# A change to a kernel

A Trainium2 kernel in Tile. Each change is traced through the code before it is run; then its result is given, and at the end why.

## The inputs

From the reference program:

~~~python
D_MODEL = 2048
BATCH = 1
SEQ = 256
DEPTH = 1
HEAD_DIM = 128
N_HEADS = 4
BRANCH_WIDTH = N_HEADS * HEAD_DIM
N_BRANCHES = 4
DIFF_DIM = HEAD_DIM // 2
IDX_HEADS = 16
IDX_DIM = 64
TOPK_MAX = 256
DILATED_CONFIGS = ((128, 1), (512, 4), (2048, 16))
N_BUCKETS = 32
MAX_DISTANCE = 2048
BLOCK_Q = 128
RMS_EPS = 1e-6
N_BIAS_HEADS = 3 * N_HEADS
QKV_COLS = 3 * BRANCH_WIDTH
IN_SIZES = (N_BRANCHES * BRANCH_WIDTH, N_BRANCHES * D_MODEL, QKV_COLS, IDX_HEADS * IDX_DIM,
            IDX_DIM, IDX_HEADS, QKV_COLS, N_HEADS, QKV_COLS, QKV_COLS)
IN_OFFSETS = tuple(int(o) for o in np.cumsum(IN_SIZES)[:-1])
N_IN = int(sum(IN_SIZES))
MIX_WIDTH = D_MODEL
GROUP_WIDTH = MIX_WIDTH // 4
N_HEADS_PER_MIXER = GROUP_WIDTH // HEAD_DIM
CHUNK = 128
SHORT_CONV = 3
CONFORMER_CONV = 31
POOL_WINDOWS = (2, 4, 8, 16)
POOL_GROUP = GROUP_WIDTH // len(POOL_WINDOWS)
D_FF = ((8 * D_MODEL // 3 + 255) // 256) * 256
PLE_DIM = 256
EPS = 1e-6
A_COLS = 2 * GROUP_WIDTH
def setup_inputs(seed=0):
    out = dict(first_inputs(seed))
    for name, value in second_inputs(seed + 1).items():
        if name != "x":
            out[name + "_2"] = value
    return out
def setup_inputs(seed=0):
    import zlib
    import numpy as np
    out = dict(_drawn_inputs(seed))
    spreads = {}
    factors = {'diff_lk1': 5.892,
     'diff_lq2': 6.225,
     'diff_subln_w': 3.534,
     'sgu_ln_g_2': 6.134,
     'sgu_ln_b_2': 33.152,
     'sgu_b_2': 4.474,
     'cf_conv_b_2': 5.005,
     'cf_ln_g_2': 3.726,
     'cf_ln_b_2': 8.0,
     'norm_ple_g_2': 34.9,
     'pool_scale_2': 3.158,
     'norm_ffn_g_2': 3.449}
    for name, (base, spread) in spreads.items():
        noise = np.random.default_rng([zlib.crc32(name.encode()), seed]).standard_normal(out[name].shape)
        drawn = base * np.exp(spread * noise) if base else spread * noise
        out[name] = jnp.asarray(drawn.astype(out[name].dtype))
    for name, factor in factors.items():
        out[name] = (out[name] * factor).astype(out[name].dtype)
    return out
~~~

## The kernel

This version passes the check below. Parts that the changes do not touch are left out, as marked.

~~~python
import math
from contextlib import ExitStack
import numpy as np
import concourse.bass as bass
import concourse.tile as tile
from concourse import mybir
F32 = mybir.dt.float32
F32R = mybir.dt.float32r
AF = mybir.ActivationFunctionType
ALU = mybir.AluOpType
AX = mybir.AxisListType
PSUM = bass.MemoryType.PSUM
DRAM = bass.MemoryType.DRAM
P = 128
T = 256
D = 2048
KD = D // P
NB = 4
BW = 512
FF = 5632
CH = 512
# ... lines 22 to 29 left out
NHL = 3
# ... lines 31 to 34 left out
def shape_constants():
# ... lines 36 to 47 left out
    mult = ((d <= 128).astype(int) + ((d % 4 == 0) & (d <= 512)) + ((d % 16 == 0) & (d <= 2048))) * (dist >= 0)
# ... lines 49 to 61 left out
    for g, w in enumerate(POOL_WINDOWS):
# ... lines 63 to 78 left out
NCOL = sum(n for _, n in COLS)
# ... lines 80 to 84 left out
def layouts(inputs):
    cols = np.concatenate([np.asarray(inputs[n]).reshape(-1, P) for n, _ in COLS]).T
# ... lines 87 to 104 left out
    def step(self):
        if not self.done:
            try:
                next(self.gen)
            except StopIteration:
                self.done = True
    def finish(self):
        while not self.done:
            self.step()
FFN_PLAN = dict(
# ... lines 115 to 120 stand in the diff
    order=("P1", "r0", "r1", "P5", "bl", "P6", "P3", "P7", "l0", "Q4", "l1", "P2", "br"),
    sums=(("b11", "b12", "r1", "after"), ("b12", "b22", "r1", "after"), ("b11", "b22", "bl", "before"), ("b11", "b21", "P3", "before")),
    ends=("P3", "l1"),
    late=("P2", "P5", "Q4", "bl"),
)
class Load:
    def __init__(self, src, nk, ncols):
        self.src, self.nk, self.ncols = src, nk, ncols
        self.v = None
    def flat(self):
        return self.v.rearrange("p k n -> p (k n)")
class Unit:
    def __init__(self, src, nk, ncols, fn, load=None):
        self.nk, self.ncols, self.fn = nk, ncols, fn
        self.load = load or Load(src, nk, ncols)
        self.loads = [] if src is None else [self.load]
# ... lines 137 to 139 left out
        self.before, self.after = [], []
        self.late = False
class Kernel:
# ... lines 143 to 147 left out
    def add(self, gen, slow=False, name=None):
        lane = self.slow if slow else self.fast
        t = Task(gen, lane)
        lane.append(t)
        if name is not None:
            self.named[name] = t
        return t
# ... lines 155 to 164 left out
    def need(self, name):
        t = self.named[name]
        while not t.done:
            f = t.lane[0]
            f.finish()
            t.lane.remove(f)
    def gemm(self, w, kts, lhs, evac, fresh=None, need=None, sizes=(4,), add=True, bank=None):
        groups, i = [], 0
        while i < len(kts):
            size = sizes[min(len(groups), len(sizes) - 1)]
            groups.append(kts[i : i + size])
            i += size
        st, units = {}, []
        for gi, g in enumerate(groups):
            r, o = divmod(g[0][0], 4)
            src = w[r][:, o * CH : (o + len(g)) * CH].rearrange("p (k n) -> p k n", n=CH)
            def fn(hi, lo, gi=gi, g=g):
                if gi == 0 and fresh is not None:
                    fresh()
                if need is not None:
                    self.need(need(gi))
                if gi == 0:
                    st["ps"] = [bank() if bank else self.mm() for _ in range(2)]
                    st["lhs"] = lhs()
                last = gi == len(groups) - 1
                for i, (_, lk) in enumerate(g):
                    for m in range(2):
                        self.product(st["ps"][m], st["lhs"], lk, m, hi[:, i, :], lo[:, i, :], gi == 0 and i == 0, last and i == len(g) - 1)
                if last:
                    evac(st["ps"])
            units.append(Unit(src, len(g), CH, fn))
        if add:
            self.units += units
        return units
    def product(self, ps, lhs, k, m, hi, lo, first, last):
        nc, (xh, xl), ts = self.nc, lhs, slice(m * P, m * P + P)
# ... lines 201 to 203 left out
    def plan_loads(self):
        items = self.units
        for i, u in enumerate(items):
            for x in u.loads:
                x.need, x.unit = i, u
            u.load.last = i
            for pair in u.before + u.after:
                for x in pair:
                    x.last = i
        windows = [(items.index(u) + NHL - 1, items.index(v)) for u, v in self.windows]
        free = [-1] * (NRAW + NWIDE)
        loads = [x for u in items for x in u.loads]
        for x in loads:
            x.slot = min(range(NRAW), key=lambda n: free[n])
            x.after = free[x.slot]
            for u, v in windows:
                if u < x.need and x.last < v:
                    n = min(range(NRAW, NRAW + NWIDE), key=lambda n: free[n])
                    if max(free[n], u) < x.after:
                        x.slot, x.after = n, max(free[n], u)
            assert x.after < x.need
            free[x.slot] = x.last
        return loads
    def run_units(self):
        nc, total = self.nc, len(self.units)
        loads, hl = self.plan_loads(), {}
        def fetch(j):
            while loads and loads[0].after <= j:
                x = loads.pop(0)
                pool = self.pw if x.slot < NRAW else self.pS
# ... lines 234 to 236 left out
                for n in x.unit.parts if x.unit.load is x else [x.nk]:
                    first = x.unit is self.units[0]
                    if x.unit.load is x and not first:
                        x.unit.beside(k, k + n)
                    nc.sync.dma_start(out=x.v[:, k : k + n, :], in_=x.src[:, k : k + n, :])
# ... lines 242 to 244 left out
        def plus(pairs):
            for x, y in pairs:
                nc.vector.tensor_tensor(out=x.flat(), in0=x.flat(), in1=y.flat(), op=ALU.add)
        fetch(-1)
        for j in range(total + NHL - 1):
            q = j - (NHL - 1)
            late = j < total and self.units[j].late
            if late:
                self.units[q].fn(*hl.pop(q))
            if j < total:
# ... lines 255 to 258 left out
                plus(u.before)
                vv = u.load.flat()
                k = 0
                for n in u.parts:
                    u.pre(k, k + n)
                    o = slice(k * u.ncols, (k + n) * u.ncols)
                    nc.scalar.copy(out=hi[:, o], in_=vv[:, o])
                    nc.vector.tensor_tensor(out=lo[:, o], in0=vv[:, o], in1=hi[:, o].bitcast(F32), op=ALU.subtract)
                    k += n
                plus(u.after)
                hl[j] = [x[:, :c].rearrange("p (k n) -> p k n", k=u.nk) for x in (hi, lo)]
            if q >= 0:
                if not late:
# ... lines 272 to 278 stand in the diff
        b11, b12, b21, b22 = (Load(src(w, r), 4, CH) for r in range(2) for w in (wl, wr))
        def product(key, x, hi, lo, first):
            xh, xl = x
            for k in range(4):
                for i, (x_, w_) in enumerate(((xh, lo), (xh, hi), (xl, hi))):
                    nc.tensor.matmul(
                        st[key], x_[:, k, :], w_[:, k, :], start=first and k + i == 0, stop=k == 3 and i == 2, skip_group_check=True
                    )
        def bank(key):
            st[key] = self.mm()
        def keep(key, src, scale):
            st[key] = self.pS.tile([P, CH], F32, tag="sn", name="sn", bufs=4)
            nc.scalar.activation(out=st[key], in_=st[src], func=AF.Copy, scale=scale)
# ... lines 292 to 297 stand in the diff
            nc.scalar.copy(out=st["b"], in_=st["a"])
        def p5(hi, lo):
            if need is not None:
                self.need(need)
            bank("c")
            product("c", forms()["F5"], hi, lo, True)
            keep("s5", "c", 1.0)
        def p6(hi, lo):
            product("b", forms()["F6"], hi, lo, False)
            keep("s2", "b", -1.0)
        def p7(hi, lo):
            product("b", forms()["F7"], hi, lo, False)
            bank("d")
            nc.scalar.activation(out=st["d"], in_=st["b"], func=AF.Copy, scale=-1.0)
        def left_done():
            st["left"] = st.get("left", 0) + 1
            if st["left"] == 4:
                evac_l((st["a"], st["b"]))
        def q4(hi, lo):
            product("b", block(1, 1), hi, lo, False)
            left_done()
        def p2(hi, lo):
            product("a", block(1, 0), hi, lo, False)
# ... lines 321 to 326 stand in the diff
                    then()
            return Unit(src(w, r), 4, CH, fn)
        form = lambda load, fn: Unit(None, 4, CH, fn, load)
        it = {
            "P1": form(b11, p1),
            "P5": form(b11, p5),
            "P3": form(b22, lambda hi, lo: product("c", forms()["F3"], hi, lo, False)),
            "P6": form(b11, p6),
            "P2": form(b21, p2),
            "P7": form(b12, p7),
            "l0": rest(wl, 2, "ab", left_done),
            "l1": rest(wl, 3, "ab", left_done),
            "Q4": form(b11, q4),
        }
        it["r0"], it["r1"] = rest(wr, 2, "cd"), rest(wr, 3, "cd")
        ends = [lambda: evac_r(0, st["c"], st["s2"]), lambda: evac_r(1, st["d"], st["s5"])]
        return it, ends, dict(b11=b11, b12=b12, b21=b21, b22=b22)
    def weave(self, pairs, plan, more=None):
        def then(u, f):
            fn = u.fn
            def both(hi, lo):
                fn(hi, lo)
# ... lines 349 to 355 stand in the diff
            own.update(old)
            seq = [own[k] for k in plan["order"]]
            for x, y, k, when in plan["sums"]:
                u = own[k]
                (u.before if when == "before" else u.after).append((ld[x], ld[y]))
            for key, x in ld.items():
                for u in seq:
                    if u.load is x or any(x in p for p in u.before + u.after):
                        if u.load is x:
                            u.loads.insert(0, x)
                        else:
                            u.loads.append(x)
                        break
            for k in plan["late"]:
                own[k].late = True
            for k, f in zip(plan["ends"], ends):
                then(own[k], f)
            self.units += seq
            old, ends = {k: it[k] for k in ("r0", "r1")}, after
        self.units += [old["r0"], old["r1"]]
        for f in ends:
            then(old["r1"], f)
    def forms_of(self, lhs, out):
        nc = self.nc
        hi, lo = lhs
        f = self.pS.tile([P, 4, 2, 4, P], F32R, tag="forms", name="forms")
        for n, key in enumerate(("F5", "F6", "F3", "F7")):
            out[key] = (f[:, n, 0], f[:, n, 1])
        for k in (0, 2):
            x = []
            for r in range(2):
                t = self.pS.tile([P, CH], F32, tag="sn", name="fx", bufs=4).rearrange("p (k t) -> p k t", k=2)
                ks = slice(4 * r + k, 4 * r + k + 2)
                nc.vector.tensor_tensor(out=t, in0=hi[:, ks, :].bitcast(F32), in1=lo[:, ks, :].bitcast(F32), op=ALU.add)
                x.append(t)
            s = [self.pS.tile([P, CH], F32, tag="sn", name="fs", bufs=4).rearrange("p (f k t) -> p f k t", f=2, k=2) for _ in range(2)]
            s5, s6, s3, s7 = s[0][:, 0], s[0][:, 1], s[1][:, 0], s[1][:, 1]
            a11, a21, a12, a22 = x[0][:, :, 0:P], x[0][:, :, P:T], x[1][:, :, 0:P], x[1][:, :, P:T]
            sub = lambda o, p, q: nc.vector.tensor_tensor(out=o, in0=p, in1=q, op=ALU.subtract)
            sub(s5, a21, a22)
            sub(s7, a11, a21)
            sub(s6, s5, a11)
            nc.vector.tensor_tensor(out=s3, in0=s6, in1=a12, op=ALU.add)
            for src, key in ((s5, "F5"), (s7, "F7"), (s6, "F6"), (s3, "F3")):
                h, l = (y[:, k : k + 2, :] for y in out[key])
# ... lines 401 to 410 stand in the diff
        nc = self.nc
        k = s.shape[-1]
        nc.gpsimd.tensor_scalar(out=out, in0=s, scalar1=1.0 / n, scalar2=EPS, op0=ALU.mult, op1=ALU.add)
        nc.gpsimd.tensor_tensor(out=out, in0=out, in1=self.mhalf[:, :k], op=ALU.pow)
    def split_ps(self, dst, k0, bank, n, scale=None):
        nc = self.nc
        hi, lo = dst
        if scale is None:
            h = hi[:, k0 : k0 + n, :].rearrange("p k t -> p (k t)")
            l = lo[:, k0 : k0 + n, :].rearrange("p k t -> p (k t)")
            nc.scalar.copy(out=h, in_=bank[:, : n * T])
            nc.vector.tensor_tensor(out=l, in0=bank[:, : n * T], in1=h.bitcast(F32), op=ALU.subtract)
            return
        for i in range(n):
            b = bank[:, i * T : (i + 1) * T]
            nc.scalar.activation(out=hi[:, k0 + i, :], in_=b, func=AF.Copy, scale=scale(k0 + i))
            nc.vector.scalar_tensor_tensor(
                out=lo[:, k0 + i, :], in0=b, scalar=scale(k0 + i), in1=hi[:, k0 + i, :].bitcast(F32), op0=ALU.mult, op1=ALU.subtract
            )
    def split_sb(self, dst, k0, src, n):
        nc = self.nc
        hi, lo = dst
        h, l = hi[:, k0 : k0 + n, :], lo[:, k0 : k0 + n, :]
        nc.scalar.copy(out=h, in_=src)
        nc.vector.tensor_tensor(out=l, in0=src, in1=h.bitcast(F32), op=ALU.subtract)
    def turn(self, src, nblk, k0, dst, scale=None):
        for b0 in range(0, nblk, 2):
            bank = self.bank()
            for i in range(2):
                for m in range(2):
                    self.transpose(bank[:, i * T + m * P : i * T + m * P + P], src(m)[:, (b0 + i) * P : (b0 + i + 1) * P])
            self.split_ps(dst, k0 + b0, bank, 2, scale)
    def turn_plain(self, src, dst):
        nc = self.nc
        for b0 in (0, 2):
            bank = self.bank()
            for i in range(2):
                for m in range(2):
                    self.transpose(bank[:, i * T + m * P : i * T + m * P + P], src[:, m, (b0 + i) * P : (b0 + i + 1) * P])
            v = bank.rearrange("p (i t) -> p i t", i=2)
            if b0 == 0:
                nc.scalar.copy(out=dst[:, b0 : b0 + 2, :], in_=v)
            else:
                nc.vector.tensor_copy(out=dst[:, b0 : b0 + 2, :], in_=v)
    def build(self):
        tc, nc, a = self.tc, self.nc, self.a
        with ExitStack() as es:
            es.enter_context(tc.manual_schedule())
            pc = es.enter_context(tc.tile_pool(name="pc", bufs=1))
            self.pw = es.enter_context(tc.tile_pool(name="pw", bufs=3))
            self.pA = es.enter_context(tc.tile_pool(name="pA", bufs=1))
# ... lines 462 to 470 stand in the diff
            self.left1 = ExitStack()
            self.p1 = self.left1.enter_context(tc.tile_pool(name="p1", bufs=1))
            self.right = ExitStack()
            self.mhalf = pc.tile([P, 8], F32, name="mhalf")
            nc.gpsimd.memset(self.mhalf, -0.5)
            self.stat = self.pst.tile([P, 64], F32, name="stat")
            self.rs = self.pst.tile([P, 32], F32, name="rs")
            nc.scalar.copy(out=self.stat[:, 0:8], in_=self.mhalf)
            self.cols = pc.tile([P, NCOL], F32, name="cols")
# ... lines 480 to 494 left out
            for _ in range(6):
# ... lines 496 to 503 left out
    def mm(self):
        self.nmm += self.five
        pool = self.psX if self.five and self.nmm % 5 == 0 else self.psM
        return pool.tile([P, CH], F32, tag="mm", name="mm")
    def to_five(self):
        self.five, self.nmm = True, 0
    def start(self):
# ... lines 511 to 517 left out
        def split(k0, k1):
            for k in range(k0, k1):
                nc.scalar.activation(out=hi[:, k, :], in_=raw[:, k, :], func=AF.Copy, scale=gain(k))
                nc.vector.scalar_tensor_tensor(
                    out=lo[:, k, :], in0=raw[:, k, :], scalar=gain(k), in1=hi[:, k, :].bitcast(F32), op0=ALU.mult, op1=ALU.subtract
                )
        k = 0
        for parts, u in zip(START, self.units):
            u.parts = parts
            u.beside = lambda k0, k1, k=k: load(k + k0, k + k1)
            u.pre = lambda k0, k1, k=k: split(k + k0, k + k1)
# ... lines 529 to 531 left out
        def stats():
            for _ in range(n - 4):
                yield
            part = p1.tile([P, 3, T], F32, name="part")
            for i, (k0, k1) in enumerate(((0, 6), (6, 12), (12, 16))):
                sq = p1.tile([P, 4, 384], F32, tag=("L", "C", "eT")[i], name="sq", bufs=1).rearrange("p s u -> p (s u)")[:, : (k1 - k0) * T]
                nc.scalar.activation(out=sq, in_=raw[:, k0:k1, :].rearrange("p k t -> p (k t)"), func=AF.Square)
                nc.vector.tensor_reduce(out=part[:, i, :], in_=sq.rearrange("p (k t) -> p t k", t=T), axis=AX.X, op=ALU.add)
# ... lines 540 to 542 left out
            for m in range(2):
                for i in range(3):
                    nc.tensor.matmul(bank[:, m : m + 1], part[:, i, m * P : m * P + P], self.ones, start=i == 0, stop=i == 2)
            nc.vector.tensor_copy(out=self.stat[:, 8:10], in_=bank[:, 0:2])
            self.rpow(self.rs[:, 0:2], self.stat[:, 8:10], D)
        self.add(stats(), name="stats")
    def r0(self, m):
        return self.rs[:, m : m + 1]
    def bias_setup(self):
# ... lines 552 to 566 left out
        def gen():
            for _ in range(len(START) + 1):
# ... lines 569 to 578 left out
            for g in range(3):
                src = bass.AP(tensor=base.tensor, offset=base.offset + g * 1536 + 127, ap=[[12 * 384 - 1, P], [384, 4], [1, T]])
                nc.gpsimd.dma_start(out=self.bias[:, g * 4 : g * 4 + 4, :], in_=src)
            nc.gpsimd.dma_start(out=self.upper, in_=a["c_upper"])
            nc.gpsimd.dma_start(out=self.bf, in_=a["fox_b_f"].to_broadcast([P, 4]))
            for i, n in enumerate(("diff_lq1", "diff_lk1", "diff_lq2", "diff_lk2")):
                nc.gpsimd.dma_start(out=self.lamv[:, i, :], in_=a[n].to_broadcast([P, 64]))
            nc.gpsimd.dma_start(out=self.subln, in_=a["diff_subln_w"].to_broadcast([P, P]))
        self.add(gen(), slow=True)
    def softmax4(self, q, k, scale, bias0, bias1, op):
# ... lines 589 to 592 left out
        b0 = self.bank()
        for s in range(4):
            nc.tensor.matmul(b0[:, s * P : s * P + P], q(s)[:, 0:P], k(s)[:, 0:P], start=True, stop=True)
        for i, (bi, sl) in enumerate(bias0):
            o = L[:, sl, 0:P]
            nc.vector.scalar_tensor_tensor(out=o, in0=b0.rearrange("p (s u) -> p s u", s=4)[:, sl], scalar=scale, in1=bi, op0=ALU.mult, op1=op)
        for h in range(2):
# ... lines 600 to 603 left out
            nc.vector.scalar_tensor_tensor(
                out=L[:, 2 * h : 2 * h + 2, P:], in0=b1.rearrange("p (s u) -> p s u", s=2), scalar=scale, in1=bias1(h), op0=ALU.mult, op1=op
# ... lines 606 to 614 left out
    def weigh(self, slots, v, vh, out):
# ... lines 616 to 618 left out
        for j in range(3):
            bank = self.bank()
            for i, s in enumerate(slots):
                self.transpose(bank[:, i * P : i * P + P], L[:, s, j * P : j * P + P])
            w = n * P
            dst = eT[:, j, :n, :].rearrange("p s t -> p (s t)")
            if j == 1:
                nc.vector.tensor_copy(out=dst, in_=bank[:, :w])
            else:
                nc.scalar.copy(out=dst, in_=bank[:, :w])
        yield
        for m in range(2):
            bank = self.bank()
            for i, h in enumerate(vh):
# ... lines 633 to 648 left out
    def first_block_units(self):
# ... lines 650 to 659 left out
        def after_stats(evac):
            def gen(ps):
                evac(ps)
                yield from ()
            return lambda ps: self.add(gen(ps))
        def tok_evac(then):
            def evac(ps):
                self.need("stats")
                t = p1.tile([P, 2, CH], F32, tag="tok", name="tok", bufs=2)
                for m in range(2):
                    nc.scalar.activation(out=t[:, m, :], in_=ps[m], func=AF.Copy, scale=self.r0(m))
                then(t)
            return evac
        def v_evac(key):
            def evac(ps):
                t = p1.tile([P, 2, CH], F32, tag="v", name="v", bufs=2)
                for m in range(2):
                    nc.scalar.activation(out=t[:, m, :], in_=ps[m], func=AF.Copy, scale=self.r0(m))
                st[key] = t
                self.add(self.attend[key](), slow=True, name=key)
# ... lines 680 to 689 left out
        self.gemm(w(C_IQ), kx, xl, after_stats(tok_evac(iq_then(0))), sizes=[sum(p) for p in START])
        self.gemm(w(C_IQ + CH), kx, xl, tok_evac(iq_then(1)))
        self.small_unit()
        def q_then(key):
            def then(t):
                def gen():
                    yield
                    st[key + "q"] = p1.tile([P, 4, T], F32, tag="q", name="qT", bufs=2)
                    self.turn_plain(t, st[key + "q"])
                self.add(gen())
            return then
        def k_then(key):
            def then(t):
                def gen():
                    yield
                    k = [p1.tile([P, 4, T], F32, tag="k", name="kT", bufs=3) for _ in range(2 if key == "diff" else 1)]
                    st[key + "k"] = k
                    if key == "diff":
                        nc.gpsimd.memset(k[0][64:128], 0.0)
                        nc.gpsimd.memset(k[1][0:64], 0.0)
                        for b0 in (0, 2):
                            bank = self.bank()
                            for i in range(2):
                                for m in range(2):
                                    self.transpose(bank[:, i * T + m * P : i * T + m * P + P], t[:, m, (b0 + i) * P : (b0 + i + 1) * P])
# ... lines 715 to 722 left out
        for key, c0 in (("dsa", C_DSA), ("fox", C_FOX), ("diff", C_DIFF), ("dil", C_DIL)):
# ... lines 724 to 767 left out
        order = [(b, c) for b in range(NB) for c in range(4)]
        wg = lambda b, c: w(C_GATE + b * D + c * CH)
        def gate(b, c, fresh=None):
# ... lines 771 to 773 left out
        def right_evac(b, c):
            def part(m, ps, plus):
                nc.vector.tensor_tensor(out=plus, in0=ps, in1=plus, op=ALU.add)
                s = sig[b, c, m] = self.p2.tile([P, CH], F32, tag="sig", name="sig", bufs=4)
                nc.scalar.activation(out=s, in_=plus, func=AF.Sigmoid, scale=self.r0(m))
            return part
        def after(f, fn):
# ... lines 781 to 784 left out
        forms = self.gforms = {}
# ... lines 786 to 788 left out
        pairs = [
# ... lines 790 to 797 left out
        self.windows = [(first, stop)]
# ... lines 799 to 825 left out
    def turn_gen(self, src, k0, dst, scale=None):
        yield
        self.turn(src, 4, k0, dst(), scale)
# ... lines 829 to 839 left out
    def square(self, pool, src, j, scale=1.0):
# ... lines 841 to 846 left out
    def to_merge(self):
# ... lines 848 to 852 left out
        pR = self.right.enter_context(tc.tile_pool(name="pR", bufs=1, side="right"))
        self.R = pR.tile([P, 2, D], F32, name="R")
        self.wide = ExitStack()
        self.pS = self.wide.enter_context(tc.tile_pool(name="pS", bufs=1, side="right"))
        self.add(self.forms_of(self.xT, self.gforms), slow=True, name="gforms")
# ... lines 858 to 867 left out
        self.add(gen(), name=("m", c))
# ... lines 869 to 939 left out
    def bias_slices(self, h0):
        b0 = [(self.bias[:, h0 : h0 + 4, P:T], slice(0, 4))]
# ... lines 942 to 975 left out
        bank = self.bank()
# ... lines 977 to 984 left out
        nc.scalar.copy(out=cum[:4, :], in_=bank[:4, T : 2 * T])
# ... lines 986 to 1004 left out
    def diff(self):
# ... lines 1006 to 1016 left out
        for g in range(2):
            h0 = 2 * g
            bt = self.bias[:, 4 + h0 : 6 + h0, :]
            b0 = [(bt[:, i : i + 1, P:T].to_broadcast([P, 2, P]), slice(2 * i, 2 * i + 2)) for i in range(2)]
# ... lines 1021 to 1050 left out
    def dil(self):
        st = self.st1
        q, k = st["dilq"], st["dilk"][0]
        b0, b1 = self.bias_slices(8)
# ... lines 1055 to 1057 left out
    def to_mixers(self):
# ... lines 1059 to 1061 left out
        p4 = self.p4 = self.left.enter_context(self.tc.tile_pool(name="p4", bufs=1))
        self.oT = self.new_B()
        ld = nc.gpsimd.dma_start
        wr = self.wm = p4.tile([P, 4, P], F32, name="wm")
        ld(out=wr, in_=a["l_sguT"])
# ... lines 1067 to 1075 left out
        nc.gpsimd.affine_select(out=wr, in_=wr, pattern=[[0, 4], [1, P]], compare_op=ALU.is_ge, fill=0.0, base=0, channel_multiplier=-1)
    def second_block_units(self):
# ... lines 1078 to 1087 left out
        def act(key, func):
            def evac(ps):
                t = mx[key] = tok()
                for m in range(2):
                    nc.scalar.activation(out=t[:, m, :], in_=ps[m], func=func, scale=rr(m))
            return evac
        def gated(key, out, pad, then):
            def evac(ps):
                t = mx.pop(key)
# ... lines 1097 to 1118 left out
        def conformer():
# ... lines 1120 to 1123 left out
            for _ in conv_ops(x, acc, 31, self.cols, self.col["cf_conv_w_2"]):
# ... lines 1125 to 1131 left out
            nc.vector.tensor_tensor(out=acc, in0=acc, in1=bank[:, None, :T].to_broadcast([P, 4, T]), op=ALU.subtract)
# ... lines 1133 to 1149 left out
            for ct in range(4):
                nc.scalar.activation(
                    out=acc[:, ct, :], in_=acc[:, ct, :], func=AF.Silu, scale=self.cols[:, g + ct : g + ct + 1], bias=self.cols[:, b + ct : b + ct + 1]
                )
            self.split_sb(self.oT, 8, acc, 4)
        self.gemm(w[6], kx, ul, act("cg", AF.Sigmoid), fresh=self.to_mixers, need=lambda gi: ("u", gi))
        self.gemm(w[5], kx, ul, gated("cg", "hc", 30, lambda: self.add(conformer(), slow=True, name="oc")))
        def sgu_norm():
# ... lines 1158 to 1173 left out
            for m in range(2):
                for h in range(4):
                    j, hs = m * 4 + h, slice(h * P, h * P + P)
                    nc.scalar.activation(out=v[:, m, hs], in_=v[:, m, hs], func=AF.Identity, bias=st[:, j : j + 1], scale=st[:, 8 + j : 9 + j])
# ... lines 1178 to 1194 left out
        def u_evac(ps):
            act("u", AF.Gelu_apprx_tanh)(ps)
            u = mx["u"]
            def gen():
                yield
                sp = mx["sp"]
                for b0 in (0, 2):
                    bank = self.bank()
                    for i in range(2):
                        for m in range(2):
                            self.transpose(bank[:, i * T + m * P : i * T + m * P + P], u[:, m, (b0 + i) * P : (b0 + i + 1) * P])
                    o = sp[:, b0 : b0 + 2, :]
# ... lines 1207 to 1209 left out
        self.gemm(w[1], kx, ul, v_evac)
        self.gemm(w[0], kx, ul, u_evac)
        def shortconv():
# ... lines 1213 to 1215 left out
            for _ in conv_ops(mx["ch"], acc, 3, self.cols, self.col["sc_conv_w_2"]):
                pass
        def bg_evac(ps):
            act("bg", AF.Copy)(ps)
            t = mx["bg"]
            def gen():
                yield
                acc = mx["sc"]
                for b0 in (0, 2):
                    bank = self.bank()
                    for i in range(2):
                        for m in range(2):
                            self.transpose(bank[:, i * T + m * P : i * T + m * P + P], t[:, m, (b0 + i) * P : (b0 + i + 1) * P])
                    o = acc[:, b0 : b0 + 2, :]
# ... lines 1230 to 1232 left out
        self.gemm(w[2], kx, ul, act("h", AF.Copy))
        self.gemm(w[4], kx, ul, gated("h", "ch", 2, lambda: self.add(shortconv())))
        self.gemm(w[3], kx, ul, bg_evac)
        def d_evac(ps):
            act("d", AF.Copy)(ps)
            z = mx["d"]
            def gen():
                yield
                pt = tr()
                for g0 in (0, 2):
# ... lines 1243 to 1251 left out
                    (nc.scalar.copy if g0 else nc.vector.tensor_copy)(out=pt[:, g0 : g0 + 2, :], in_=v)
                yield
                for g0 in (0, 2):
# ... lines 1255 to 1258 left out
                    self.split_ps(self.oT, 12 + g0, bank, 2, lambda k: self.cols[:, ps_ + k - 12 : ps_ + k - 11])
            self.add(gen(), name="od")
        self.gemm(w[7], kx, ul, d_evac)
        def mo_evac(c):
            def evac(ps):
                cs = slice(c * CH, c * CH + CH)
                if c == 0:
                    self.yT2 = self.new_A()
                for m in range(2):
                    r = self.R[:, m, cs]
# ... lines 1269 to 1271 left out
                self.add(self.turn_gen(lambda m: self.R[:, m, cs], 4 * c, lambda: self.yT2, self.wcol("norm_ffn_g_2")), name=("h2", c))
# ... lines 1273 to 1278 left out
        kts = kx[:8] + kx[12:16] + kx[8:12]
        us = [self.gemm(wo[c], kts, lambda: self.oT, mo_evac(c), need=lambda gi: names[gi], add=False) for c in range(4)]
        self.units += us[0][:2] + us[1][:2] + [us[0][2], us[1][2], us[0][3], us[1][3]] + us[2] + us[3]
        self.ffn_units()
    def to_ffn(self):
        self.left.close()
        self.left = ExitStack()
        self.p5 = self.left.enter_context(self.tc.tile_pool(name="p5", bufs=1))
        self.wide = ExitStack()
        self.pS = self.wide.enter_context(self.tc.tile_pool(name="pS", bufs=1))
    def to_tail(self):
        self.wide.close()
        nc, a = self.nc, self.a
        p6 = self.p6 = self.left.enter_context(self.tc.tile_pool(name="p6", bufs=1))
# ... lines 1293 to 1295 left out
        nc.gpsimd.dma_start(out=self.fg, in_=a["final_norm_g_2"][None, :].to_broadcast([P, D]))
        t = p6.tile([P, 2, 2, T], F32R, name="pT")
        self.pT = (t[:, 0], t[:, 1])
        def gen():
            for _ in range(4):
                yield
            self.split_sb(self.pT, 0, pt, 2)
        self.add(gen(), slow=True, name="pT")
    def ffn_units(self):
        nc, a = self.nc, self.a
# ... lines 1306 to 1312 stand in the diff
                nc.scalar.activation(out=s, in_=ps[m], func=AF.Silu, scale=r3(m))
        def up_evac(g, i):
            def part(m, ps, plus=None):
                s = sg[m]
                if plus is not None:
                    nc.vector.tensor_tensor(out=plus, in0=ps, in1=plus, op=ALU.add)
                    ps = plus
                nc.vector.scalar_tensor_tensor(out=s, in0=ps, scalar=r3(m), in1=s, op0=ALU.mult, op1=ALU.mult)
                if m == 1:
# ... lines 1322 to 1328 stand in the diff
        def down_evac(g, c):
            def evac(ps):
                cs = slice(c * CH, c * CH + CH)
                for m in range(2):
                    r = self.R[:, m, cs]
                    nc.vector.tensor_tensor(out=r, in0=r, in1=ps[m], op=ALU.add)
                if g < 2:
                    return
                for m in range(2):
                    self.square(self.p6, self.R[:, m, cs], m * 4 + c)
                if c == 0:
                    self.y3T = self.new_A()
                self.add(self.turn_gen(lambda m: self.R[:, m, cs], 4 * c, lambda: self.y3T, self.wcol("norm_ple_g_2")), name=("h3", c))
                if c == 3:
# ... lines 1343 to 1368 stand in the diff
        def pg_evac(ps):
            for m in range(2):
                s = sg[m] = self.p5.tile([P, CH], F32, tag="sg", name="sg", bufs=2)
                nc.scalar.activation(out=s, in_=ps[m], func=AF.Sigmoid, scale=r4(m))
        def pp_evac(c):
            def evac(ps):
                cs = slice(c * CH, c * CH + CH)
                for m in range(2):
                    r, s = self.R[:, m, cs], sg[m]
# ... lines 1378 to 1380 left out
                def gen():
                    yield
                    for m in range(2):
                        r = self.R[:, m, cs]
                        nc.vector.tensor_tensor(out=r, in0=r, in1=self.fg[:, cs], op=ALU.mult)
                    if c == 2:
                        part = self.stat[:, 8:16].rearrange("p (m c) -> p m c", c=4)[:, :, 0:3]
                        nc.vector.tensor_reduce(out=self.stat[:, 60:62], in_=part, axis=AX.X, op=ALU.add)
# ... lines 1389 to 1391 left out
        for c in range(3):
            self.gemm(wpg[c], kx, lambda: self.y3T, pg_evac, need=(lambda gi: ("h3", gi)) if c == 0 else None)
            self.gemm(wpp[c], [(0, 0), (1, 1)], lambda: self.pT, pp_evac(c), need=(lambda gi: "pT") if c == 0 else None)
        cs = slice(3 * CH, D)
        gate = self.gemm(wpg[3], kx, None, None, add=False)
        proj = self.gemm(wpp[3], [(0, 0), (1, 1)], None, None, add=False)
        units, kept, ps = gate + proj, {}, {}
        def tile_of(m, i):
            hi, lo = kept[i]
            if i == 0:
                ps["g", m] = self.mm()
# ... lines 1403 to 1405 left out
            if i == 3:
                ps["s"] = self.p5.tile([P, CH], F32, tag="sg", name="sg", bufs=2)
                nc.scalar.activation(out=ps["s"], in_=ps["g", m], func=AF.Sigmoid, scale=r4(m))
            if i == 4:
                pp = self.mm()
                for k in range(2):
                    self.product(pp, self.pT, k, m, hi[:, k, :], lo[:, k, :], k == 0, k == 1)
                r, s = self.R[:, m, cs], ps["s"]
# ... lines 1414 to 1417 left out
        for i, u in enumerate(units):
# ... lines 1419 to 1428 left out
    def finish(self, m):
# ... lines 1430 to 1435 left out
        for c in range(4):
            cs = slice(c * CH, c * CH + CH)
            r = self.R[:, m, cs]
            if c % 2 == 0:
                nc.scalar.activation(out=r, in_=r, func=AF.Copy, scale=s)
# ... lines 1441 to 1448 left out
).split()
def kernel(**inputs):
    import concourse.bacc as bacc
    from concourse.bass_utils import run_bass_kernel_spmd
# ... lines 1453 to 1466 left out
~~~

## The check

Each version is built for the chip and then run in the instruction-level simulator with its race detector on. The run must end, and the outputs must be finite and agree with the reference within bounds. A version can fail by a data race, a semaphore race, a deadlock, NaN or inf, wrong values, a read of memory that it has not written, or a refusal by the build. The simulator fills memory that was never written with NaN and refuses most reads of bytes that still belong to an earlier tile. Tile gives a tile its slot at its first write; tiles of one tag take their slots in the order in which the code first writes them, while other ready work may be reordered; a deadlock over slots is found when the kernel is built.

## Change 1, to the kernel above

~~~diff
--- before.py
+++ after.py
@@ -115,6 +115,12 @@
     order=("r0", "P1", "P5", "r1", "P3", "P6", "P2", "P7", "l0", "l1", "Q4"),
     sums=(("b11", "b12", "P1", "after"), ("b11", "b22", "r1", "after"), ("b12", "b22", "P6", "after"), ("b11", "b21", "l1", "before")),
     ends=("P6", "P7"),
+    late=("P5", "l1"),
+)
+DOWN_PLAN = dict(
+    order=("r0", "P1", "P5", "r1", "P3", "P6", "P2", "P7", "l0", "Q4", "l1"),
+    sums=(("b11", "b12", "P1", "after"), ("b11", "b22", "r1", "after"), ("b12", "b22", "P6", "after"), ("b11", "b21", "l0", "before")),
+    ends=("P3", "P6"),
     late=("P5", "l1"),
 )
 GATE_PLAN = dict(
@@ -272,7 +278,7 @@
                     self.units[q].fn(*hl.pop(q))
                 self.pump()
             fetch(j)
-    def pair_units(self, wl, wr, lhs, forms, evac_l, evac_r, need=None):
+    def pair_units(self, wl, wr, lhs, forms, evac_l, evac_r, need=None, rows=None):
         nc = self.nc
         src = lambda w, r: w[r].rearrange("p (k n) -> p k n", n=CH)
         st = {}
@@ -292,6 +298,9 @@
         def block(r, m):
             return [x[:, 4 * r : 4 * r + 4, m * P : m * P + P] for x in lhs()]
         def p1(hi, lo):
+            if rows is not None:
+                self.need(rows(0))
+                self.need(rows(1))
             bank("a")
             bank("b")
             product("a", block(0, 0), hi, lo, True)
@@ -321,6 +330,8 @@
             left_done()
         def rest(w, r, keys, then=None):
             def fn(hi, lo):
+                if rows is not None:
+                    self.need(rows(r))
                 for m, key in enumerate(keys):
                     product(key, block(r, m), hi, lo, False)
                 if then is not None:
@@ -349,7 +360,9 @@
                 f()
             u.fn = both
         old, ends = dict(zip(("r1", "r0"), (self.units.pop(), self.units.pop()))), ()
+        plans = plan if isinstance(plan, list) else [plan] * len(pairs)
         for n, (it, after, ld) in enumerate(pairs):
+            plan = plans[n]
             if more:
                 old["bl"], old["br"] = more[n]
             own = {k: u for k, u in it.items() if k not in ("r0", "r1")}
@@ -401,10 +414,81 @@
                 nc.scalar.copy(out=h, in_=src)
                 nc.vector.tensor_tensor(out=l, in0=src, in1=h.bitcast(F32), op=ALU.subtract)
             yield
-    def bank(self):
+    def form_place(self, tag, lhs, out):
+        f = self.pS.tile([P, 3, 2, 4, P], F32R, tag=tag, name="forms")
+        for n, key in enumerate(("F5", "F6", "F3")):
+            out[key] = (f[:, n, 0], f[:, n, 1])
+        out["F7"] = tuple(x[:, 0:4, P:T] for x in lhs)
+    def sum_tools(self, lhs, out):
+        nc = self.nc
+        def part(v, w, r, m, op):
+            for x in lhs:
+                nc.vector.tensor_tensor(out=v, in0=w, in1=x[:, 4 * r : 4 * r + 4, m * P : m * P + P].bitcast(F32), op=op)
+                w = v
+        def split(key, v):
+            h, l = out[key]
+            nc.scalar.copy(out=h, in_=v)
+            nc.vector.tensor_tensor(out=l, in0=v, in1=h.bitcast(F32), op=ALU.subtract)
+        return part, split
+    def sums_of(self, lhs, out, s, pause):
+        part, split = self.sum_tools(lhs, out)
+        for key, r, m, op in (("F5", 1, 1, ALU.subtract), ("F6", 0, 0, ALU.subtract), ("F3", 1, 0, ALU.add)):
+            part(s, s, r, m, op)
+            split(key, s)
+            for _ in range(pause):
+                yield
+    def forms_in_banks(self, lhs, out, plain):
+        nc = self.nc
+        self.form_place("forms", lhs, out)
+        part, split = self.sum_tools(lhs, out)
+        def whole(r, m):
+            h, l = (x[:, 4 * r : 4 * r + 4, m * P : m * P + P].bitcast(F32) for x in lhs)
+            v = self.bank().rearrange("p (k t) -> p k t", k=4)
+            nc.vector.tensor_tensor(out=v, in0=h, in1=l, op=ALU.add)
+            return v
+        yield from self.sums_of(lhs, out, whole(0, 1), 1)
+        s = whole(0, 0)
+        part(s, s, 0, 1, ALU.subtract)
+        for _ in range(plain):
+            yield
+        split("F7", s)
+    def turn_forms(self, src, i, dst, out):
+        nc = self.nc
+        yield
+        if i == 0:
+            self.form_place("aforms", dst, out)
+            part, split = self.sum_tools(dst, out)
+            x = []
+            for m in range(2):
+                x.append(self.bank(1 - m).rearrange("p (k t) -> p k t", k=4))
+                for k in range(4):
+                    self.transpose(x[m][:, k], src(m)[:, k * P : k * P + P])
+            out["a11"] = tuple(t[:, 0:4, 0:P] for t in dst)
+            split("a11", x[0])
+            out["s"] = x[1]
+            yield
+            s = x[0]
+            part(s, x[1], 0, 0, ALU.subtract)
+            h, l = out["F7"]
+            nc.scalar.activation(out=h, in_=s, func=AF.Copy, scale=-1.0)
+            nc.vector.scalar_tensor_tensor(out=l, in0=s, scalar=-1.0, in1=h.bitcast(F32), op0=ALU.mult, op1=ALU.subtract)
+        else:
+            for b0 in (0, 2):
+                bank = self.bank(1 + b0 // 2)
+                for j in range(2):
+                    for m in range(2):
+                        self.transpose(bank[:, j * T + m * P : j * T + m * P + P], src(m)[:, (b0 + j) * P : (b0 + j + 1) * P])
+                self.split_ps(dst, 4 + b0, bank, 2)
+            yield
+            yield from self.sums_of(dst, out, out["s"], 2)
+    def bank(self, n=None):
         self.nat += 1
-        pool = self.psX if not self.five and self.nat % 4 == 0 else self.psA
-        return pool.tile([P, CH], F32, tag="mm" if pool is self.psX else "at", name="at")
+        if not self.five and self.nat % 4 == 0:
+            return self.psX.tile([P, CH], F32, tag="mm", name="at")
+        if n is None:
+            n = self.nps % 3
+            self.nps += 1
+        return self.psA.tile([P, CH], F32, tag=f"at{n}", name="at")
     def transpose(self, out, in_):
         self.nc.tensor.transpose(out, in_, self.ident[: in_.shape[0], : in_.shape[0]])
     def rpow(self, out, s, n):
@@ -462,9 +546,9 @@
             self.pst = es.enter_context(tc.tile_pool(name="pst", bufs=1))
             self.psM = es.enter_context(tc.tile_pool(name="psM", bufs=4, space=PSUM))
             self.psX = es.enter_context(tc.tile_pool(name="psX", bufs=1, space=PSUM))
-            self.psA = es.enter_context(tc.tile_pool(name="psA", bufs=3, space=PSUM))
+            self.psA = es.enter_context(tc.tile_pool(name="psA", bufs=1, space=PSUM))
             self.five = False
-            self.nat = self.nmm = 0
+            self.nat = self.nmm = self.nps = 0
             self.pd = es.enter_context(tc.tile_pool(name="pd", bufs=1, space=DRAM))
             self.left = ExitStack()
             self.py = self.left.enter_context(tc.tile_pool(name="py", bufs=1))
@@ -1306,7 +1390,7 @@
         kx = [(k, k) for k in range(KD)]
         wg, wu, wd = a["t_w_gate_2"], a["t_w_up_2"], a["t_w_down_2"]
         r3 = lambda m: self.rs[:, 6 + m : 7 + m]
-        sg, forms = {}, {}
+        sg, forms, aforms = {}, {}, {}
         def gate_evac(ps):
             for m in range(2):
                 s = sg[m] = self.p5.tile([P, CH], F32, tag="sg", name="sg", bufs=2)
@@ -1322,7 +1406,10 @@
                     t = [sg[0], sg[1]]
                     if i == 0:
                         self.actT = self.new_B()
-                    self.add(self.turn_gen(lambda m: t[m], 4 * i, lambda: self.actT), name=("act", g, i))
+                    if g < 2 and i < 2:
+                        self.add(self.turn_forms(lambda m: t[m], i, self.actT, aforms), name=("act", g, i))
+                    else:
+                        self.add(self.turn_gen(lambda m: t[m], 4 * i, lambda: self.actT), name=("act", g, i))
             return part
         def both(part):
             return lambda ps: [part(m, ps[m]) for m in range(2)]
@@ -1343,26 +1430,40 @@
                     self.total(58, 0, 2)
                     self.rpow(self.rs[:, 10:12], self.stat[:, 58:60], D)
             return evac
+        def down_right(c):
+            def part(m, ps, plus):
+                r = self.R[:, m, c * CH : (c + 1) * CH]
+                nc.vector.tensor_tensor(out=r, in0=r, in1=ps, op=ALU.add)
+                nc.vector.tensor_tensor(out=r, in0=r, in1=plus, op=ALU.add)
+            return part
+        def fresh():
+            self.to_ffn()
+            self.add(self.forms_in_banks(self.yT2, forms, 2), name="forms")
+        lhs, act, pairs, plans = lambda: self.yT2, lambda: self.actT, [], []
         c0 = 0
         for g, n in enumerate((4, 4, 3)):
-            lhs, pairs = lambda: self.yT2, []
             for i in range(n):
                 if g == 0 and i == 0:
-                    def fresh():
-                        self.to_ffn()
-                        self.add(self.forms_of(self.yT2, forms), name="forms")
                     ffn0 = self.gemm(wg[0], kx, lhs, gate_evac, fresh=fresh, need=lambda gi: ("h2", gi))[0]
                     self.gemm(wu[0], kx, lhs, both(up_evac(0, 0)))
                 else:
                     need = "forms" if g == 0 and i == 1 else None
                     pairs.append(self.pair_units(wg[c0 + i], wu[c0 + i], lhs, lambda: forms, gate_evac, up_evac(g, i), need))
-            self.weave(pairs, FFN_PLAN)
-            kts = [(c0 * 4 + k, k) for k in range(4 * n)]
-            for c in range(4):
-                tail = g == 2 and c == 0
-                us = self.gemm(wd[c], kts, lambda: self.actT, down_evac(g, c), fresh=self.to_tail if tail else None, need=lambda gi, g=g: ("act", g, gi))
-                if tail:
-                    self.windows.append((ffn0, us[0]))
+                    plans.append(FFN_PLAN)
+            if g < 2:
+                for c in (0, 2):
+                    rows = lambda r, g=g, c=c: ("act", g, r)
+                    wds = [w_[4 * g : 4 * g + 4] for w_ in (wd[c], wd[c + 1])]
+                    pairs.append(self.pair_units(*wds, act, lambda: aforms, down_evac(g, c), down_right(c + 1), None, rows))
+                    plans.append(DOWN_PLAN if c == 0 else FFN_PLAN)
+            else:
+                self.weave(pairs, plans)
+                kts = [(c0 * 4 + k, k) for k in range(4 * n)]
+                for c in range(4):
+                    tail = c == 0
+                    us = self.gemm(wd[c], kts, act, down_evac(g, c), fresh=self.to_tail if tail else None, need=lambda gi, g=g: ("act", g, gi))
+                    if tail:
+                        self.windows.append((ffn0, us[0]))
             c0 += n
         wpg, wpp = a["t_w_ple_gate_2"], a["t_w_ple_proj_2"]
         r4 = lambda m: self.rs[:, 10 + m : 11 + m]
~~~

### Trace

1. The diff, hunk by hunk.
 - DOWN_PLAN is new: Q4 stands before l1, the b21 sum is before l0, ends are P3 and P6.
 - `pair_units` gets `rows`; p1 needs rows 0 and 1, and `rest` needs row r.
 - `weave` takes a list of plans.
 - `forms_in_banks` builds F5, F6, F3 in a 12 KiB tile "forms" and puts F7 into `lhs[:, 0:4, P:T]`. `turn_forms` does likewise for actT in a tile "aforms".
 - `bank` gets tags at0, at1, at2; psA has bufs=1.
 - `ffn_units` turns the down products of g=0 and g=1 into pairs, in one weave of 14 pairs.

2. DOWN_PLAN weights. P1 uses b11; after it b11 becomes b11+b12, for P5. After r1, b22 is added, for P6. After P6, b12 += b22 serves P7. Before l0, b11 += b21 serves Q4. P6, the last reader of the earlier b11, was split before l0, and b21 arrived with P2. Each split sees the same combination as in FFN_PLAN. The names r0, P1, P5, r1, P3, P6, P2, P7, l0, Q4, l1 cover the eleven units.

3. Ends of the preceding pair. Do `ends` at P3 read `st["c"]` before the old r0 and r1 finished? The order is r0 (0), P1, P5, r1 (3), P3 (4), so both products precede. The old s2 and s5 were kept in the old pair. With "sn" bufs=4, each pair takes two, so the third pair reuses tiles freed in the second pair's ends.

4. PSUM banks of `mm`. The sequence per pair is a, b, c (P5), d (P7). At P5 old c, old d, a, b and c are live: five, which the rotation of psM's four plus psX gives. This also shows that `five` is already true here, because the FFN pairs of the passing version needed it and `to_ffn` does not set it. New d takes the place of old c, freed at P6 in FFN_PLAN and P3 in DOWN_PLAN, before P7. The next a replaces old d, freed at P7 or P6. No wait points forward.

5. F7 overwrites a21 of yT2 (rows 0 to 3, tokens 128 to 255). Does the wu[0] gemm still read it? The task is added in wg[0] unit 0. It yields once after each of F5, F6, F3, then twice, and splits F7 on its sixth step. The pump's body is left out; with one step after each unit and an immediate start, the steps fall at wg0, wg1, wg2, wg3, wu0, wu1. The unit wu0 reads k 0 to 3 in its `fn` before its pump, so step six is later. A pending h2 task only delays it. `need("h2", gi)` finishes earlier lane entries, not forms behind them. P5 forces forms, and its order is after wu2, which `weave` popped as r0; wu3 reads k 12 to 15. Later pairs read block(0,0), block(1,0), block(1,1) and rows 2, 3, never block(0,1). This place closes under that pump.

6. Values of the forms. `whole(0,1)` is a21; minus (1,1) gives a21-a22 = F5; minus (0,0) gives F6; plus (1,0) gives F3. F7 = a11 - a21. These equal the removed `sub` lines. Each `part` has one PSUM input and one SBUF input on VectorE, within the Trainium skill's PSUM page rule of at most one PSUM tensor input; `whole` has two SBUF inputs at partition 0.

7. `turn_forms`, i=0. x[0] is at1, x[1] is at0. a11 goes to `dst[:, 0:4, 0:P]`. After the yield x[0] = a21 - hi - lo = a21 - a11; F7 is its negative, hi by scale -1.0, lo by the multiply-subtract. `out["s"]` holds a21 in at0. For i=1, at1 and at2 serve the transposes into rows 4 to 7, then `sums_of` runs on at0. All rows it reads, (1,1), (0,0), (1,0), are written before.

8. Can an unnumbered `bank()` hit at0 while a21 is held, so that slots deadlock? The lane is served from `lane[0]` in `need`. In g=0 forms is ahead of act(0,0), which is added at wu3, after P5's need. Then act(0,1) uses numbered banks. act(0,1) is added at P7 and has nine steps: P7, l0, l1, Q4, r0, P1, P5, r1, P3. act(0,2), which calls unnumbered banks, is added at the next P7. So at0 is free. g=1 repeats this. The printed FFN lines show no slow-lane bank user. Elsewhere the fixed rotation replaces three free slots: a bank held over three further psA allocations could hang, and in printed users such as `turn`, `turn_plain`, `weigh` and `stats` each bank is consumed in its own step. The left-out users cannot be judged.

9. sg tiles, tag with bufs=2. The next `gate_evac` runs at Q4 in FFN_PLAN. act is added at P7, and its second step, at l0, transposes all of both tiles. Both branches read the source wholly in that step. In the down pairs `gate_evac` is not called.

10. Rows. In DOWN_PLAN act(0,3) is added at P6; l1 asks for ("act", 0, 3) last, so the name exists. l0 asks for act 2, added in the preceding pair. P5 with `need=None` reads aforms after P1 forced rows 0 and 1. The late r0 and r1 of the c=2 pair run inside g=1's first pair, while `self.actT` is replaced only by up_evac(1,0), in the second pair. aforms is likewise rewritten only then, after the last P7 of g=0.

11. Weights and outputs. `wd[c][4g:4g+4]` with r 0 to 3 equals the former `c0 + i` with c0 = 0, 4. Left goes to R columns c, right through `down_right(c + 1)` to c+1, adding ps and then plus. g<2 returns before the squares. The plan list has 3+2+4+2+3 = 14 entries for 14 pairs; the gate's single dict is replicated. The final r0, r1 end with up_evac(2,2) before the plain down gemms need ("act", 2, gi).

12. Space. pS in the FFN has 24 KiB of forms instead of 16, so 8 KiB more per partition; the other pool sizes are left out, so the total cannot be formed.

13. Weighing. No printed line leads to a wrong read, cycle or illegal operand. The riskiest access is F7 written over a21 in yT2, closed by the two `plain` yields, which put it behind wu0. The remaining doubt is the space and the hidden bank users. The forecast is that the version will pass.

Verdict before the run: it passes the check (chance of passing: 75 in 100).

### Result

The version passed the check.

## Why change 1 passed

A near version deadlocked:

~~~text
DeadlockException: Deadlock detected!
Tile at_9326 (needed by I-9327, InstMatmult from kernel.py::493) is waiting for a slot of tag 'at1' of pool 'psA' (bufs=1); all of that tag's slots are held by at_8964.
Tile raw_9374 (needed by I-9375, InstDMACopy from kernel.py::247) is waiting for a slot of tag 'raw0' of pool 'pw' (bufs=1); all of that tag's slots are held by raw_9253.
If the tiles on a line above must be live at the same time, raise bufs= for their tag or give some of them another tag.
  line 1564, in kernel: with tile.TileContext(nc) as tc:
~~~

From that version to this one:

~~~diff
--- before.py
+++ after.py
@@ -461,5 +461,5 @@
             x = []
             for m in range(2):
-                x.append(self.bank(m).rearrange("p (k t) -> p k t", k=4))
+                x.append(self.bank(1 - m).rearrange("p (k t) -> p k t", k=4))
                 for k in range(4):
                     self.transpose(x[m][:, k], src(m)[:, k * P : k * P + P])
~~~

The easiest place to break is the bank that `turn_forms` carries from `i == 0` to `i == 1`. `out["s"] = x[1]` keeps a21 in PSUM until `sums_of` has made F5, F6 and F3. With `self.bank(1 - m)`, x[0] takes at1 and x[1] takes at0. The second call takes `self.bank(1 + b0 // 2)`, that is at1 and at2, so at0 stays untouched while it is held.

The near version had `self.bank(m)`: the carried sum sat in at1. The second call's first transposes ask for at1 again, and psA has `bufs=1`. The slot frees only after `sums_of`, whose first step subtracts block (1,1), rows 4 to 7, of which `split_ps` writes rows 4 and 5 from that same at1 bank. Neither can go first. The message names tag 'at1' of psA, held by at_8964 and wanted by at_9326 for a matmult; likely these are the carried sum and that transpose bank. The raw0 line is likely a follow-on of the stall.

The deciding rule, one live tile per slot, comes from the message and from `bufs=1` in the code. A second guard is in the queue: act(g, 2), which uses unnumbered banks, is added behind act(g, 1), and, by step 8's count of one step per unit (the pump's body is left out), only after its `sums_of` is finished.

On a chip. No chip run of this version is shown, and a pass in the simulator leaves that open.

The trace in hindsight. No step that the forecast rests on proves false here. Step 6 slips in one word: the `sub` lines are not removed, since the diff drops only the FFN's call of `forms_of`, which stays and is still called in `to_merge`. Step 7 decided it, with at1 and at2 for the second call's transposes and `sums_of` on at0; step 8 asked about unnumbered users of at0 and closed that by the task order. The trace did not spell out the cycle that swapped numbers would make, and named F7 over a21 in yT2 as the riskiest access instead. Steps 5 and 8 rested on the left-out pump, step 4 took `five` as true from the earlier version, and step 8 left hidden bank users open. The result settles, for the build and the simulator, the space doubt of step 12, the hidden rotation users and the early write of F7.

To carry over. When a change gives PSUM banks fixed tags with `bufs=1` and carries one bank from one task to the next, list the tags the next task asks for before the carried bank's last read, and check that the carried tag is not among them.
